# MoE expert overflow path: its position relative to the last expert chunk, and the PSUM tags its body uses

A Trainium2 kernel in Tile, reviewed for correctness before it was run.

## The reference

~~~python
import math
import jax, jax.numpy as jnp
from jax import lax
import numpy as np
import jax
import jax.numpy as jnp
D_MODEL = 1024
BATCH = 1
SEQ = 256
DEPTH = 2
N_HEADS = 16
HEAD_DIM = D_MODEL // N_HEADS
CONV_WIDTH = 31
D_FF = ((8 * D_MODEL // 3) + 127) // 128 * 128
N_EXPERTS = 8
TOP_K = 2
Q_BLOCK = 128
EPS = 1e-6
N_A_LAYERS = (DEPTH + 1) // 2
N_B_LAYERS = DEPTH - N_A_LAYERS
N_DENSE = (DEPTH + 1) // 2
N_MOE = DEPTH // 2
FORGET_BIAS_MEAN = 2.0
def rms_norm(x, g):
    xf = x.astype(jnp.float32)
    y = xf * lax.rsqrt(jnp.mean(xf * xf, axis=-1, keepdims=True) + EPS)
    return (y * g.astype(jnp.float32)).astype(x.dtype)
def layer_norm(x, g, b):
    xf = x.astype(jnp.float32)
    mu = jnp.mean(xf, axis=-1, keepdims=True)
    var = jnp.mean(jnp.square(xf - mu), axis=-1, keepdims=True)
    y = (xf - mu) * lax.rsqrt(var + EPS)
    return (y * g.astype(jnp.float32) + b.astype(jnp.float32)).astype(x.dtype)
def conformer_conv(h, w_in, b_in, w_dw, b_dw, ln_g, ln_b, w_out, b_out):
    u = h @ w_in + b_in
    a, gate = jnp.split(u, 2, axis=-1)
    u = a * jax.nn.sigmoid(gate)
    u = lax.conv_general_dilated(
        u, w_dw[:, None, :].astype(u.dtype),
        window_strides=(1,), padding=[(CONV_WIDTH - 1, 0)],
        dimension_numbers=("NWC", "WIO", "NWC"),
        feature_group_count=D_MODEL) + b_dw
    u = layer_norm(u, ln_g, ln_b)
    u = jax.nn.silu(u)
    return u @ w_out + b_out
def swiglu(h, w_gate, w_up, w_down):
    return (jax.nn.silu(h @ w_gate) * (h @ w_up)) @ w_down
def moe_swiglu(h, router_w, router_b, w_gate, w_up, w_down):
    logits = (h @ router_w + router_b).astype(jnp.float32)
    top_vals, top_idx = lax.top_k(logits, TOP_K)
    top_p = jax.nn.softmax(top_vals, axis=-1)
    gates = jnp.sum(jax.nn.one_hot(top_idx, N_EXPERTS, dtype=jnp.float32) * top_p[..., None], axis=-2)
    gates = gates.astype(h.dtype)
    out = jnp.zeros_like(h)
    for e in range(N_EXPERTS):
        out = out + gates[..., e:e + 1] * swiglu(h, w_gate[e], w_up[e], w_down[e])
    return out
def shared_kv(x, kv_norm, w_kvf, b_f):
    bsz, seq, _ = x.shape
    hn = rms_norm(x, kv_norm)
    proj = hn @ w_kvf
    k = proj[..., :D_MODEL].reshape(bsz, seq, N_HEADS, HEAD_DIM)
    v = proj[..., D_MODEL:2 * D_MODEL].reshape(bsz, seq, N_HEADS, HEAD_DIM)
    f_logit = proj[..., 2 * D_MODEL:].astype(jnp.float32) + b_f.astype(jnp.float32)
    logf_cum = jnp.cumsum(jax.nn.log_sigmoid(f_logit), axis=1)
    return k, v, jnp.transpose(logf_cum, (0, 2, 1))
def forgetting_attention(q, k, v, logf_cum):
    seq = q.shape[1]
    scale = HEAD_DIM ** -0.5
    qf = q.astype(jnp.float32)
    kf = k.astype(jnp.float32)
    outs = []
    for blk in range(seq // Q_BLOCK):
        q0 = blk * Q_BLOCK
        q1 = q0 + Q_BLOCK
        s = jnp.einsum("bqhd,bkhd->bhqk", qf[:, q0:q1], kf[:, :q1]) * scale
        s = s + logf_cum[:, :, q0:q1, None] - logf_cum[:, :, None, :q1]
        mask = (q0 + jnp.arange(Q_BLOCK))[:, None] >= jnp.arange(q1)[None, :]
        s = jnp.where(mask, s, -jnp.inf)
        p = jax.nn.softmax(s, axis=-1).astype(v.dtype)
        outs.append(jnp.einsum("bhqk,bkhd->bqhd", p, v[:, :q1]))
    return jnp.concatenate(outs, axis=1)
def first_inputs(seed: int = 0) -> dict:
    key = jax.random.key(seed)
    ks = jax.random.split(key, 32)
    f32 = jnp.float32
    def w(k, shape, fan_in):
        return jax.random.normal(k, shape, f32) * (fan_in ** -0.5)
    def gain(k, shape):
        return 1.0 + 0.02 * jax.random.normal(k, shape, f32)
    def bias(k, shape, scale=0.02):
        return scale * jax.random.normal(k, shape, f32)
    D = D_MODEL
    return {
        "x": jax.random.normal(ks[0], (BATCH, SEQ, D), f32),
        "mix_norm": gain(ks[1], (DEPTH, D)),
        "ffn_norm": gain(ks[2], (DEPTH, D)),
        "conv_w_in": w(ks[3], (N_A_LAYERS, D, 2 * D), D),
        "conv_b_in": bias(ks[4], (N_A_LAYERS, 2 * D)),
        "conv_w_dw": w(ks[5], (N_A_LAYERS, CONV_WIDTH, D), CONV_WIDTH),
        "conv_b_dw": bias(ks[6], (N_A_LAYERS, D)),
        "conv_ln_g": gain(ks[7], (N_A_LAYERS, D)),
        "conv_ln_b": bias(ks[8], (N_A_LAYERS, D)),
        "conv_w_out": w(ks[9], (N_A_LAYERS, D, D), D),
        "conv_b_out": bias(ks[10], (N_A_LAYERS, D)),
        "kv_norm": gain(ks[11], (D,)),
        "w_kvf": w(ks[12], (D, 2 * D + N_HEADS), D),
        "b_f": FORGET_BIAS_MEAN + 0.5 * jax.random.normal(ks[13], (N_HEADS,), f32),
        "w_q": w(ks[14], (N_B_LAYERS, D, D), D),
        "w_o": w(ks[15], (N_B_LAYERS, D, D), D),
        "ffn_w_gate": w(ks[16], (N_DENSE, D, D_FF), D),
        "ffn_w_up": w(ks[17], (N_DENSE, D, D_FF), D),
        "ffn_w_down": w(ks[18], (N_DENSE, D_FF, D), D_FF),
        "router_w": w(ks[19], (N_MOE, D, N_EXPERTS), D),
        "router_b": bias(ks[20], (N_MOE, N_EXPERTS), 0.01),
        "moe_w_gate": w(ks[21], (N_MOE, N_EXPERTS, D, D_FF), D),
        "moe_w_up": w(ks[22], (N_MOE, N_EXPERTS, D, D_FF), D),
        "moe_w_down": w(ks[23], (N_MOE, N_EXPERTS, D_FF, D), D_FF),
        "final_norm": gain(ks[24], (D,)),
    }
def first_block(x, mix_norm, ffn_norm, conv_w_in, conv_b_in, conv_w_dw, conv_b_dw, conv_ln_g, conv_ln_b,
              conv_w_out, conv_b_out, kv_norm, w_kvf, b_f, w_q, w_o, ffn_w_gate, ffn_w_up, ffn_w_down,
              router_w, router_b, moe_w_gate, moe_w_up, moe_w_down, final_norm):
    bsz, seq, _ = x.shape
    a_i = b_i = d_i = m_i = 0
    k = v = logf_cum = None
    for layer in range(DEPTH):
        h = rms_norm(x, mix_norm[layer])
        if layer < N_A_LAYERS:
            x = x + conformer_conv(h, conv_w_in[a_i], conv_b_in[a_i], conv_w_dw[a_i], conv_b_dw[a_i],
                                   conv_ln_g[a_i], conv_ln_b[a_i], conv_w_out[a_i], conv_b_out[a_i])
            a_i += 1
        else:
            if k is None:
                k, v, logf_cum = shared_kv(x, kv_norm, w_kvf, b_f)
            q = (h @ w_q[b_i]).reshape(bsz, seq, N_HEADS, HEAD_DIM)
            o = forgetting_attention(q, k, v, logf_cum).reshape(bsz, seq, D_MODEL)
            x = x + o @ w_o[b_i]
            b_i += 1
        h = rms_norm(x, ffn_norm[layer])
        if layer % 2 == 0:
            x = x + swiglu(h, ffn_w_gate[d_i], ffn_w_up[d_i], ffn_w_down[d_i])
            d_i += 1
        else:
            x = x + moe_swiglu(h, router_w[m_i], router_b[m_i], moe_w_gate[m_i], moe_w_up[m_i], moe_w_down[m_i])
            m_i += 1
    return rms_norm(x, final_norm)
N_MIXERS = 2
N_POOL_LAYERS = (DEPTH + 1) // 2
N_ATTN_LAYERS = DEPTH // 2
POOL_WINDOWS = (2, 4, 8, 16)
N_POOL_GROUPS = len(POOL_WINDOWS)
POOL_GC = D_MODEL // N_POOL_GROUPS
HEAD_DIM_2 = 64
N_HEADS_2 = D_MODEL // HEAD_DIM_2
N_KV_HEADS = 4
N_GROUPS = N_HEADS_2 // N_KV_HEADS
WINDOW = 128
BLOCK = 128
QKV_DIM = (N_HEADS_2 + 2 * N_KV_HEADS) * HEAD_DIM_2
D_FF_2 = 2816
CONV_W = 3
RMS_EPS = 1e-6
def rms_norm_2(x, g):
    xf = x.astype(jnp.float32)
    y = xf * lax.rsqrt(jnp.mean(xf * xf, axis=-1, keepdims=True) + RMS_EPS)
    return (y * g.astype(jnp.float32)).astype(x.dtype)
def alibi_slopes(n_heads):
    h = jnp.arange(1, n_heads + 1, dtype=jnp.float32)
    return jnp.exp2(-8.0 / n_heads * h)
def pool_mixer(h, w, b, scale):
    B, S, D = h.shape
    hf = h.astype(jnp.float32)
    csum = jnp.cumsum(hf, axis=1)
    t1 = jnp.arange(1, S + 1)
    outs = []
    for gi, win in enumerate(POOL_WINDOWS):
        sl = slice(gi * POOL_GC, (gi + 1) * POOL_GC)
        c = csum[..., sl]
        lo = jnp.pad(c, ((0, 0), (win, 0), (0, 0)))[:, :S]
        count = jnp.minimum(t1, win).astype(jnp.float32)
        mean = (c - lo) / count[None, :, None]
        outs.append(mean - hf[..., sl])
    p = jnp.stack(outs, axis=2).astype(h.dtype)
    y = jnp.einsum('bsgc,gcd->bsgd', p, w) + b
    return y.reshape(B, S, D) * scale
def swa_sink_attention(h, w_qkv, b_qkv, sinks, w_o):
    B, S, _ = h.shape
    nb = S // BLOCK
    qkv = h @ w_qkv + b_qkv
    q = qkv[..., :N_HEADS_2 * HEAD_DIM_2].reshape(B, nb, BLOCK, N_KV_HEADS, N_GROUPS, HEAD_DIM_2)
    k = qkv[..., N_HEADS_2 * HEAD_DIM_2:(N_HEADS_2 + N_KV_HEADS) * HEAD_DIM_2].reshape(B, S, N_KV_HEADS, HEAD_DIM_2)
    v = qkv[..., (N_HEADS_2 + N_KV_HEADS) * HEAD_DIM_2:].reshape(B, S, N_KV_HEADS, HEAD_DIM_2)
    def band(t):
        tp = jnp.pad(t, ((0, 0), (BLOCK, 0), (0, 0), (0, 0)))[:, :S]
        prev = tp.reshape(B, nb, BLOCK, N_KV_HEADS, HEAD_DIM_2)
        cur = t.reshape(B, nb, BLOCK, N_KV_HEADS, HEAD_DIM_2)
        return jnp.concatenate([prev, cur], axis=2)
    kb, vb = band(k), band(v)
    scores = jnp.einsum('bnqkgd,bnskd->bnkgqs', q, kb).astype(jnp.float32) * (HEAD_DIM_2 ** -0.5)
    qi = jnp.arange(BLOCK)[:, None]
    kj = jnp.arange(2 * BLOCK)[None, :]
    dist = qi + BLOCK - kj
    key_pos = jnp.arange(nb)[:, None] * BLOCK - BLOCK + jnp.arange(2 * BLOCK)[None, :]
    mask = ((dist >= 0) & (dist < WINDOW))[None] & (key_pos >= 0)[:, None, :]
    slopes = alibi_slopes(N_HEADS_2).reshape(N_KV_HEADS, N_GROUPS)
    bias = -slopes[:, :, None, None] * dist.astype(jnp.float32)[None, None]
    scores = jnp.where(mask[None, :, None, None], scores + bias, -jnp.inf)
    sink = sinks.astype(jnp.float32).reshape(N_KV_HEADS, N_GROUPS)[None, None, :, :, None, None]
    m = jnp.maximum(jnp.max(scores, axis=-1, keepdims=True), sink)
    p = jnp.exp(scores - m)
    denom = jnp.sum(p, axis=-1, keepdims=True) + jnp.exp(sink - m)
    probs = (p / denom).astype(v.dtype)
    o = jnp.einsum('bnkgqs,bnskd->bnqkgd', probs, vb).reshape(B, S, N_HEADS_2 * HEAD_DIM_2)
    return o @ w_o
def conv_glu_ffn(h, w_in, conv_w, conv_b, w_out):
    u = h @ w_in
    c = lax.conv_general_dilated(
        u, conv_w[:, None, :].astype(u.dtype), window_strides=(1,),
        padding=[(CONV_W - 1, 0)], dimension_numbers=('NWC', 'WIO', 'NWC'),
        feature_group_count=2 * D_FF_2) + conv_b
    a, g = c[..., :D_FF_2], c[..., D_FF_2:]
    return (a * jax.nn.silu(g)) @ w_out
def second_inputs(seed: int = 0) -> dict:
    key = jax.random.key(seed)
    ks = jax.random.split(key, 16)
    f32 = jnp.float32
    nrm = lambda k, shape, s: jax.random.normal(k, shape, f32) * s
    return {
        "x": nrm(ks[0], (BATCH, SEQ, D_MODEL), 1.0),
        "pool_w": nrm(ks[1], (N_POOL_LAYERS, N_POOL_GROUPS, POOL_GC, POOL_GC), POOL_GC ** -0.5),
        "pool_b": nrm(ks[2], (N_POOL_LAYERS, N_POOL_GROUPS, POOL_GC), 0.02),
        "pool_scale": 1.0 + nrm(ks[3], (N_POOL_LAYERS, D_MODEL), 0.05),
        "attn_w_qkv": nrm(ks[4], (N_ATTN_LAYERS, D_MODEL, QKV_DIM), D_MODEL ** -0.5),
        "attn_b_qkv": nrm(ks[5], (N_ATTN_LAYERS, QKV_DIM), 0.02),
        "attn_sinks": nrm(ks[6], (N_ATTN_LAYERS, N_HEADS_2), 0.5),
        "attn_w_o": nrm(ks[7], (N_ATTN_LAYERS, N_HEADS_2 * HEAD_DIM_2, D_MODEL), (N_HEADS_2 * HEAD_DIM_2) ** -0.5),
        "norm_mix": 1.0 + nrm(ks[8], (DEPTH, D_MODEL), 0.05),
        "norm_ffn": 1.0 + nrm(ks[9], (DEPTH, D_MODEL), 0.05),
        "ffn_w_in": nrm(ks[10], (DEPTH, D_MODEL, 2 * D_FF_2), D_MODEL ** -0.5),
        "ffn_conv_w": nrm(ks[11], (DEPTH, CONV_W, 2 * D_FF_2), CONV_W ** -0.5),
        "ffn_conv_b": nrm(ks[12], (DEPTH, 2 * D_FF_2), 0.02),
        "ffn_w_out": nrm(ks[13], (DEPTH, D_FF_2, D_MODEL), D_FF_2 ** -0.5),
        "norm_f": 1.0 + nrm(ks[14], (D_MODEL,), 0.05),
    }
def second_block(x, pool_w, pool_b, pool_scale, attn_w_qkv, attn_b_qkv, attn_sinks, attn_w_o,
              norm_mix, norm_ffn, ffn_w_in, ffn_conv_w, ffn_conv_b, ffn_w_out, norm_f):
    h = x
    for i in range(DEPTH):
        hn = rms_norm_2(h, norm_mix[i])
        j = i // N_MIXERS
        if i % N_MIXERS == 0:
            mix = pool_mixer(hn, pool_w[j], pool_b[j], pool_scale[j])
        else:
            mix = swa_sink_attention(hn, attn_w_qkv[j], attn_b_qkv[j], attn_sinks[j], attn_w_o[j])
        h = h + mix
        hn = rms_norm_2(h, norm_ffn[i])
        h = h + conv_glu_ffn(hn, ffn_w_in[i], ffn_conv_w[i], ffn_conv_b[i], ffn_w_out[i])
    return rms_norm_2(h, norm_f)
def setup_inputs(seed=0):
    out = dict(first_inputs(seed))
    for name, value in second_inputs(seed + 1).items():
        if name != "x":
            out[name + "_2"] = value
    return out
def reference(
    x, mix_norm, ffn_norm, conv_w_in, conv_b_in, conv_w_dw, conv_b_dw, conv_ln_g, conv_ln_b,
    conv_w_out, conv_b_out, kv_norm, w_kvf, b_f, w_q, w_o, ffn_w_gate, ffn_w_up, ffn_w_down,
    router_w, router_b, moe_w_gate, moe_w_up, moe_w_down, final_norm, pool_w_2, pool_b_2,
    pool_scale_2, attn_w_qkv_2, attn_b_qkv_2, attn_sinks_2, attn_w_o_2, norm_mix_2, norm_ffn_2,
    ffn_w_in_2, ffn_conv_w_2, ffn_conv_b_2, ffn_w_out_2, norm_f_2,
):
    x = first_block(
        x, mix_norm, ffn_norm, conv_w_in, conv_b_in, conv_w_dw, conv_b_dw, conv_ln_g, conv_ln_b,
        conv_w_out, conv_b_out, kv_norm, w_kvf, b_f, w_q, w_o, ffn_w_gate, ffn_w_up, ffn_w_down,
        router_w, router_b, moe_w_gate, moe_w_up, moe_w_down, final_norm,
    )
    return second_block(
        x, pool_w_2, pool_b_2, pool_scale_2, attn_w_qkv_2, attn_b_qkv_2, attn_sinks_2,
        attn_w_o_2, norm_mix_2, norm_ffn_2, ffn_w_in_2, ffn_conv_w_2, ffn_conv_b_2, ffn_w_out_2,
        norm_f_2,
    )
_drawn_inputs = setup_inputs
def setup_inputs(seed=0):
    import zlib
    import numpy as np
    out = dict(_drawn_inputs(seed))
    spreads = {}
    factors = {'pool_b_2': 2.817, 'attn_b_qkv_2': 4.136, 'ffn_conv_b_2': 3.291}
    for name, (base, spread) in spreads.items():
        noise = np.random.default_rng([zlib.crc32(name.encode()), seed]).standard_normal(out[name].shape)
        drawn = base * np.exp(spread * noise) if base else spread * noise
        out[name] = jnp.asarray(drawn.astype(out[name].dtype))
    for name, factor in factors.items():
        out[name] = (out[name] * factor).astype(out[name].dtype)
    return out
~~~

## The kernel before

This version deadlocked:

~~~text
DeadlockException: Deadlock detected!
Tile sg_10656 (needed by I-10542, BassTileConditionalBlock from kernel.py::1507) is waiting for a slot of tag 'sg' (without tag= or offset=, a tile's tag is its name) of pool 'wk' (bufs=2); only 1 of that tag's slots is held (by sg_10508), but this control-flow block can't start until as many are free as its body uses.
If the tiles on a line above must be live at the same time, raise bufs= for their tag or give some of them another tag.
  line 1738, in kernel: with _tile.TileContext(nc) as tc:
~~~

Parts that the change does not touch are left out, as marked.

~~~python
import numpy as np
import concourse.bass as bass
import concourse.tile as tile
from concourse import mybir
F32 = mybir.dt.float32
F32R = mybir.dt.float32r
I32 = mybir.dt.int32
AF = mybir.ActivationFunctionType
ALU = mybir.AluOpType
AX = mybir.AxisListType
PSUM = bass.MemoryType.PSUM
P = 128
S = 256
D = 1024
NT = D // P
FF = 2816
NP_FF = FF // 256
EPS = 1e-6
NEG = -1.0e30
NE = 8
EXP_UNITS = 33
TAPS = 31
HEAD_SCALE = 0.125
PE_TAPS = (0, 0, 7, 15)
ACT_TAPS = (9, 14, 11, 9)
AHEAD = ((9, 14), (10, 11), (3, 4))
RAW_BUFS = 6
HIGH_BUFS = 4
LOW_BUFS = 3
VECS = ["gm0", "gf0", "gkv", "gm1", "gf1", "gfin", "hm0", "hf0", "hm1", "hf1", "hfin"]
CONST_A = [(n, 8) for n in VECS] + [
    ("cbin", 16), ("cwdw", 8 * TAPS), ("cbdw", 8), ("lng", 8), ("lnb", 8), ("cbo", 8),
    ("ident", 128), ("one", 128)]
CONST_B = [("pb", 8), ("psc", 8), ("bq", 8), ("bk", 2), ("sink", 16),
# ... lines 35 to 37 left out
CONST_C = [("bv", 256), ("dist", 384)]
# ... lines 39 to 44 left out
OFF_A, NA = offsets(CONST_A)
OFF_B, NB = offsets(CONST_B)
OFF_C, NC = offsets(CONST_C)
QPERM = [h for i in range(4) for h in (i, 4 + i)] + [h for i in range(4) for h in (8 + i, 12 + i)]
# ... lines 49 to 99 left out
PLAN = unit_plan()
# ... lines 101 to 113 left out
BAND = -1
# ... lines 115 to 175 left out
BANDS = (0, 258, 518, 782, 1054)
# ... lines 177 to 184 left out
def shape_constants():
# ... lines 186 to 196 left out
    out["lt8"] = np.tile((e[None, :] < e[:, None]).reshape(1, 64), (P, 2))
# ... lines 198 to 231 left out
def pack(I):
    I = {k: np.asarray(v) for k, v in I.items()}
# ... lines 234 to 236 left out
class Stream:
# ... lines 238 to 244 left out
    def load(self, room=None):
# ... lines 246 to 249 left out
        if t is None:
            t = self.rawp.tile([P, 2048], F32, name="raw")
# ... lines 252 to 259 left out
    def load_halves(self, between):
        for i in range(2):
            self.raw[i] = self.rawp.tile([P, 2048], F32, name="raw")
# ... lines 263 to 282 left out
    def h(self, most=9):
        while most and self.nh < min(len(self.order), self.pos + HIGH_BUFS + self.over):
            i = self.nh
            if i not in self.native:
# ... lines 287 to 290 left out
                self.hi[i] = own() if own else self.hp.tile([P, 2048], F32R, name="wh")
                self.nc.scalar.activation(out=self.hi[i], in_=self.raw[i], func=AF.Copy)
            self.nh += 1
    def l(self, most=9):
        while most and self.nl < min(self.nh, self.pos + LOW_BUFS + self.over):
            i = self.nl
            if i not in self.native:
# ... lines 298 to 300 left out
                t = self.lo[i] = own() if own else self.lp.tile([P, 2048], F32R, name="wl")
# ... lines 302 to 322 left out
ALL = ("conv", "ffn", "att", "moe", "pool", "ffa", "at2", "ffb")
# ... lines 324 to 327 left out
class Builder:
    def __init__(self, tc, A, phases, ctx):
# ... lines 330 to 332 left out
        self.cp = ep(tc.tile_pool(name="consts", bufs=1))
        self.rawp = ep(tc.tile_pool(name="rawp", bufs=RAW_BUFS))
        self.hp = ep(tc.tile_pool(name="hp", bufs=HIGH_BUFS))
        self.lp = ep(tc.tile_pool(name="lp", bufs=LOW_BUFS))
        self.b8 = ep(tc.tile_pool(name="b8", bufs=6))
        self.wk = ep(tc.tile_pool(name="wk", bufs=2))
        self.sm = ep(tc.tile_pool(name="sm", bufs=3))
        self.dram = ep(tc.tile_pool(name="dram", bufs=1, space=bass.MemoryType.DRAM))
        self.ps = ep(tc.tile_pool(name="ps", bufs=4, space=PSUM))
        ep(tc.manual_schedule())
        self.x = self.cp.tile([P, NT, S], F32, name="x")
        self.ca = self.cp.tile([P, NA], F32, name="ca")
        self.cb = self.cp.tile([P, NB], F32, name="cb")
# ... lines 346 to 360 left out
        self.identr = self.cp.tile([P, P], F32R, name="identr")
        self.cmaskr = self.cp.tile([P, P], F32R, name="cmaskr")
        self.dummy = self.cp.tile([P, 1], F32, name="dummy")
# ... lines 364 to 377 left out
    def big(self, dt, name):
        return self.b8.tile([P, 2048], dt, name=name, tag="b8")
    def bank(self, tag, dt=F32):
        return self.ps.tile([P, 512], dt, name="ps_" + tag, tag=tag)
# ... lines 382 to 391 left out
    def unit_B(self, tag, xs, fresh=False):
        if fresh:
            return self.units_fresh(tag, xs, 1)[0]
        H, L = self.st.cur()
# ... lines 396 to 419 left out
    def unit_down(self, acc, acts, first, last, tiles=range(NT)):
        units = [self.st.cur(i) for i in range(len(acts))]
        for j in tiles:
            o = acc[j // 2][:, (j % 2) * S:(j % 2 + 1) * S]
            for i, (xh, xl) in enumerate(acts):
                H, L = units[i]
# ... lines 426 to 430 left out
    def unit_down_rows(self, acc, acts, last, ts=range(2)):
        units = [self.st.cur(i) for i in range(len(acts))]
        for t in ts:
            for q in range(2):
                for i, (xh, xl) in enumerate(acts):
                    H, L = units[i]
# ... lines 437 to 446 left out
    def parts(self):
        t = self.wk.tile([P, 1024], F32R, name="parts", tag="y4", bufs=3)
# ... lines 449 to 472 left out
    def rstd(self, ss):
        v = self.sm.tile([P, 2], F32, name="v")
# ... lines 475 to 478 left out
    def rsqrt(self, v, n=2):
        nc = self.nc
        yi = self.sm.tile([P, n], I32, name="yi", tag="yi%d" % n)
        nc.vector.tensor_scalar(yi, v.bitcast(I32), 1, None, op0=ALU.logical_shift_right)
        y = self.sm.tile([P, n], F32, name="y0", tag="y0%d" % n)
# ... lines 484 to 487 left out
    def rsqrt_act(self, v, n=2):
        nc = self.nc
        w = self.sm.tile([P, n], F32, name="rv", tag="yi%d" % n)
        nc.vector.reciprocal(out=w, in_=v)
        y = self.sm.tile([P, n], F32, name="y0", tag="y0%d" % n)
        nc.scalar.activation(out=y, in_=w, func=AF.Sqrt)
        return self.newton(v, y, n)
    def newton(self, v, y, n):
        nc = self.nc
        a = self.sm.tile([P, n], F32, name="na", tag="na%d" % n)
        nc.vector.tensor_tensor(out=a, in0=y, in1=y, op=ALU.mult)
        b = self.sm.tile([P, n], F32, name="nb", tag="nb%d" % n)
        nc.vector.scalar_tensor_tensor(b, a, -0.5, v, op0=ALU.mult, op1=ALU.mult)
        y2 = self.sm.tile([P, n], F32, name="ny", tag="ny%d" % n)
# ... lines 502 to 510 left out
    def bcast_out(self, ps, name="rb"):
        rb = self.wk.tile([P, S], F32, name=name, tag="rb")
# ... lines 513 to 518 left out
    def square(self, b):
        sq = self.wk.tile([P, 512], F32, name="sq", tag="w1", bufs=4)
# ... lines 521 to 567 left out
    def conv(self):
        nc, st = self.nc, self.st
        W = TAPS - 1 + S
# ... lines 571 to 614 left out
        def glu(p, gps, aps, up, m):
            w = slice(m * S, (m + 1) * S)
            t = self.wk.tile([P, S], F32, name="gs")
            g, a = gps[:, w], aps[:, w]
            if p == 0:
                nc.vector.tensor_tensor(out=t, in0=g, in1=rb, op=ALU.mult)
                a = self.wk.tile([P, S], F32, name="us")
# ... lines 622 to 626 left out
        def tap_act(p, up, i):
            k = PE_TAPS[p] + i
            d = self.rows(cc, p) if i == 0 else self.wk.tile([P, 512], F32, name="pr", tag=("sg", "us")[i % 2])
# ... lines 630 to 651 left out
        def padded():
            up = self.wk.tile([P, 2 * W], F32, name="up", tag="w1", bufs=4)
# ... lines 654 to 665 left out
        def squares(b):
            sq[b] = self.wk.tile([P, 512], F32, name="csq", tag="y4", bufs=3)
# ... lines 668 to 730 left out
        mean = self.sm.tile([P, 2], F32, name="mu")
# ... lines 732 to 758 left out
        for col, t in ((0, self.rows(cc, 3)), (4, sq[3])):
            half = self.wk.tile([P, S], F32, name="half", tag="rb")
# ... lines 761 to 765 left out
        d = self.sm.tile([P, 2], F32, name="dmu")
        nc.vector.tensor_scalar(d, ss[:, 0:4:2], 1.0 / D, None, op0=ALU.mult)
        v = self.sm.tile([P, 2], F32, name="v")
        nc.vector.tensor_scalar(v, ss[:, 4:8:2], 1.0 / D, EPS, op0=ALU.mult, op1=ALU.add)
        d2 = self.sm.tile([P, 2], F32, name="dmu2")
# ... lines 771 to 806 left out
    def ffn(self, xs, total, conv=None, rows=None, pair=False):
# ... lines 808 to 810 left out
        def scaled(ps, name):
            t = self.wk.tile([P, 512], F32, name=name)
# ... lines 813 to 816 left out
        def convolved(ps, tile0, name):
            W = S + 2
            up = self.wk.tile([P, 2 * W], F32, name="cu", tag="w1", bufs=4)
# ... lines 820 to 822 left out
            o = self.wk.tile([P, 512], F32, name=name)
# ... lines 824 to 836 left out
        def gate_out(p, gps):
            t = scaled(gps, "gs") if conv is None else convolved(gps, 22 + 2 * p, "gs")
            sg = self.wk.tile([P, 512], F32, name="sg")
# ... lines 840 to 842 left out
        for p in range(NP_FF):
# ... lines 844 to 866 left out
            nc.vector.tensor_tensor(out=u, in0=u, in1=sg, op=ALU.mult)
            ah, al = self.parts()
            nc.scalar.activation(out=ah, in_=u, func=AF.Copy)
            if len(pend) == 2:
                if acc is None:
# ... lines 872 to 879 left out
                st.h()
            nc.vector.tensor_tensor(out=al, in0=u, in1=ah.bitcast(F32), op=ALU.subtract)
            st.l()
            pend.append((ah, al))
        if rows:
            for t in range(2):
# ... lines 886 to 892 left out
    def unit_A(self, ps, xs, t, k0, nk, n, first, last):
        H, L = self.st.cur()
# ... lines 895 to 900 left out
    def gates_f(self, xs, rb, wfh, wfl):
# ... lines 902 to 907 left out
        z = self.wk.tile([16, S], F32, name="fz", tag="w1", bufs=4)
        nc.vector.tensor_tensor(out=z, in0=ps[:16, :S], in1=rb[:16, :], op=ALU.mult)
        nc.vector.tensor_scalar(z, z, self.c("bf")[:16, :], None, op0=ALU.add)
        e = self.wk.tile([16, S], F32, name="fe", tag="w1", bufs=4)
# ... lines 912 to 916 left out
    def gates_cum_a(self, lt):
# ... lines 918 to 921 left out
        ls = self.sm.tile([P, 32], F32, name="fl", bufs=1)
        nc.vector.tensor_copy(out=ls, in_=ps[:, 0:32])
        return ls
    def gates_cum_b(self, ls):
# ... lines 926 to 933 left out
        cq = self.sm.tile([P, 32], F32, name="cq", bufs=1)
# ... lines 935 to 939 left out
        ct = self.wk.tile([16, S], F32, name="ct", tag="w1", bufs=4)
        nc.vector.tensor_copy(out=ct, in_=pt[:16, :S])
        dram = self.dram.tile([16, S], F32, name="cdram")
        nc.gpsimd.dma_start(out=dram, in_=ct)
        return cq, dram
    def gates_rows(self, dram, pair):
        t = self.wk.tile([P, 512], F32, name="ck", tag=("us", "sg")[pair % 2])
# ... lines 947 to 949 left out
    def att_scores(self, q, qo, kt, ko, g, bias, top, low, sinks=None):
# ... lines 951 to 960 left out
        def maxima(i):
            m = tops[i] = self.sm.tile([P, 2], F32, name="mx", bufs=4)
# ... lines 963 to 969 left out
        def quotients(i):
# ... lines 971 to 973 left out
            rd = self.sm.tile([P, 2], F32, name="rd", bufs=4)
# ... lines 975 to 992 left out
    def softmax_exp(self, s, nm, sink):
        nc = self.nc
        d = self.sm.tile([P, 2], F32, name="den", bufs=4)
# ... lines 996 to 1000 left out
        if sink is not None:
            es = self.sm.tile([P, 2], F32, name="es", bufs=4)
# ... lines 1003 to 1021 left out
    def att1(self, upd):
        nc, st = self.nc, self.st
        wfh = self.sm.tile([P, 128], F32R, name="wfh", bufs=1)
        wfl = self.sm.tile([P, 128], F32R, name="wfl", bufs=1)
# ... lines 1026 to 1069 left out
        def q_unit(g, tag):
            ps = self.unit_B("g", mx)
            st.adv()
            q = self.wk.tile([P, 512], F32, name="gs")
# ... lines 1074 to 1076 left out
        def bias(h, ps):
            for c0 in (0, S):
                self.mm(ps[:, c0:c0 + P], self.identr, self.cmaskr, False, True)
            s = self.wk.tile([P, 384], F32, name="s", tag="w1", bufs=4)
# ... lines 1081 to 1094 left out
    def att_core(self, order, q_unit, v_unit, scores, values):
        st = self.st
        q, ss, pts, os, acc = {}, {}, {}, {}, None
        for what in order:
# ... lines 1099 to 1112 left out
            elif what[0] == "t":
                pts[g] = []
                for i in range(4):
                    if i % 2 == 0:
                        pair = self.wk.tile([P, 768], F32, name="pt", tag="y4", bufs=3)
# ... lines 1118 to 1136 left out
    def router(self, upd, gather_start):
# ... lines 1138 to 1140 left out
        rw = self.sm.tile([P, 64], F32, name="rwg", bufs=1)
# ... lines 1142 to 1146 left out
        ss = self.sm.tile([P, 4], F32, name="ss", bufs=1)
        v = self.sm.tile([P, 2], F32, name="v")
        for b in range(4):
# ... lines 1150 to 1161 left out
            for t in range(2):
                sq = self.wk.tile([P, 512], F32, name="sq", tag="w1", bufs=4)
# ... lines 1164 to 1175 left out
        lg = self.sm.tile([P, 16], F32, name="lg", bufs=1)
# ... lines 1177 to 1189 left out
        sel = self.sm.tile([P, 16], F32, name="sel", bufs=1)
        gate = self.sm.tile([P, 16], F32, name="gate", bufs=1)
        c = self.wk.tile([P, 512], F32, name="cmp", tag="gs")
# ... lines 1193 to 1214 left out
        pos = self.sm.tile([P, 16], F32, name="pos", bufs=1)
# ... lines 1216 to 1218 left out
        cnt = self.sm.tile([P, 9], I32, name="cnt", bufs=1)
        nc.vector.tensor_copy(out=cnt[:, 0:8], in_=cps[:, 0:8])
        nc.vector.tensor_reduce(out=cnt[:, 8:9], in_=cps[:, 0:8], op=ALU.max, axis=AX.X)
        self.cnt = cnt
        def gates():
            for t in range(2):
                l = lg[:, 8 * t:8 * t + 8]
                nm = self.sm.tile([P, 1], F32, name="rm", bufs=2)
                nc.vector.tensor_reduce(out=nm, in_=l, op=ALU.max, axis=AX.X, negate=True)
                ex = self.sm.tile([P, 8], F32, name="ex", bufs=2)
                nc.scalar.activation(out=ex, in_=l, func=AF.Exp, bias=nm)
                d = self.sm.tile([P, 1], F32, name="rden", bufs=2)
                nc.vector.scalar_tensor_tensor(ex, ex, 1.0, sel[:, 8 * t:8 * t + 8], op0=ALU.mult, op1=ALU.mult,
                                               accum_out=d)
                rd = self.sm.tile([P, 1], F32, name="rrd", bufs=2)
                nc.vector.reciprocal(out=rd, in_=d)
                nc.vector.tensor_scalar(gate[:, 8 * t:8 * t + 8], ex, rd, None, op0=ALU.mult)
        return hh, hl, sel, gate, pos, gates
    def moe(self, upd):
        nc, st = self.nc, self.st
        iota = self.c("iota")
        xg = {}
        def gather_start(p, sel, pos):
            m = self.wk.tile([P, 512], F32R, name="selm", tag="us")
            for t in range(2):
                for i in range(2):
                    e = 8 * t + 2 * p + i
                    nc.vector.tensor_scalar(m[:, t * S + i * P:t * S + i * P + P], iota, pos[:, e:e + 1],
                                            sel[:, e:e + 1], op0=ALU.is_equal, op1=ALU.mult)
            xg[p] = (self.big(F32R, "xgh"), self.big(F32R, "xgl"), m)
        def gather_mm(p, b, ps, which):
            m = xg[p][2]
            for i in which:
                for jj in range(2):
                    j = 2 * b + jj
                    for t in range(2):
                        self.mm(ps[:, jj * S:(jj + 1) * S], (hh, hl)[i][:, 1024 * t + j * P:1024 * t + j * P + P],
                                m[:, t * S:(t + 1) * S], i + jj + t == 0, i + t == 2)
        def gather_out(p, b, ps):
            h, l, _m = xg[p]
            for jj in range(2):
                j = 2 * b + jj
                w, o, g = slice(j * S, (j + 1) * S), ps[:, jj * S:(jj + 1) * S], self.c("gf1", j, 1)
                nc.scalar.activation(out=h[:, w], in_=o, func=AF.Copy, scale=g)
                nc.vector.scalar_tensor_tensor(l[:, w], o, g, h[:, w].bitcast(F32), op0=ALU.mult, op1=ALU.subtract)
        def gather_step(p, b):
            ps = self.bank("acc")
            gather_mm(p, b, ps, (0, 1))
            gather_out(p, b, ps)
        def gates_pos(e):
            sg = self.wk.tile([P, S], F32, name="sgt", tag="w1", bufs=4)
            for t in range(2):
                c = 8 * t + e
                nc.vector.tensor_scalar(sg[:, t * P:(t + 1) * P], iota, pos[:, c:c + 1], gate[:, c:c + 1],
                                        op0=ALU.is_equal, op1=ALU.mult)
            return sg
        def gates_T(sg):
            ps = self.bank("acc")
            for t in range(2):
                nc.tensor.transpose(ps[:, t * P:(t + 1) * P], sg[:, t * P:(t + 1) * P], self.ident)
            g = self.sm.tile([P, 1], F32, name="gsl", bufs=2)
            o = self.wk.tile([P, S], F32R, name="selT", tag="rb")
            nc.scalar.activation(out=sg, in_=ps[:, :S], func=AF.Copy, accum_out=g)
            nc.vector.tensor_scalar(o, ps[:, :S], 0.0, None, op0=ALU.is_gt)
            return o, g
        def outputs(yps, g):
            h = self.wk.tile([P, 1024], F32R, name="yh", tag="y4", bufs=3)
            ls = []
            for q in range(2):
                w = slice(512 * q, 512 * q + 512)
                l = self.wk.tile([P, 512], F32R, name="yl", tag="w1", bufs=4)
                nc.scalar.activation(out=h[:, w], in_=yps[q], func=AF.Copy, scale=g)
                nc.vector.scalar_tensor_tensor(l, yps[q], g, h[:, w].bitcast(F32), op0=ALU.mult, op1=ALU.subtract)
                ls.append(l)
            return h, ls
        def scatter_mm(y, selT, b):
            ps = self.bank("acc")
            h, ls = y
            for jj in range(2):
                j = 2 * b + jj
                o = ps[:, jj * S:(jj + 1) * S]
                self.mm(o, h[:, j * P:(j + 1) * P], selT, True, False)
                self.mm(o, ls[j // 4][:, (j % 4) * P:(j % 4 + 1) * P], selT, False, True)
            return ps
        def scatter(y, selT):
            for b in range(4):
                self.plus(self.x2(b), scatter_mm(y, selT, b))
        def unit_rows(ps, xh, xl, e):
            for u in range(2):
                H, L = st.cur()
                for k in range(4):
                    kk = u * 4 + k
                    a = slice(kk * S + (e % 2) * P, kk * S + (e % 2) * P + P)
                    w = slice(k * 512, (k + 1) * 512)
                    self.mm3(ps, xh[:, a], xl[:, a], H[:, w], L[:, w], kk == 0, kk == NT - 1)
                st.adv()
                if u == 0:
                    st.h()
                    st.l()
        hh, hl, sel, gate, pos, gates = self.router(upd, gather_start)
        for q in range(2):
            ps = [self.bank("acc") for _ in range(2)]
            for i in range(2):
                for b in range(2):
                    gather_mm(0, 2 * q + b, ps[b], (i,))
                    if i:
                        gather_out(0, 2 * q + b, ps[b])
        st.h()
        st.l()
        seq = [(e, c) for e in range(NE) for c in range(6)]
        act = None
        yps = None
        todo = []
        def down(ah, al, e, c, ahead=True):
            nonlocal yps
            if c == 0:
                yps = [self.bank("acc") for _ in range(2)]
            nm = 4 if c < 5 else 2
            for u in range(nm // 2):
                H, L = st.cur()
                for mm in range(2):
                    m = 2 * u + mm
                    a = slice(m * P, (m + 1) * P)
                    first = c == 0 and m == 0
                    last = c == 5 and m == nm - 1
                    for q in range(2):
                        w = slice(mm * 1024 + q * 512, mm * 1024 + q * 512 + 512)
                        self.mm3(yps[q], ah[:, a], al[:, a], H[:, w], L[:, w], first, last)
                if ahead:
                    st.done()
                else:
                    st.adv()
                    if u == 0 and c < 5:
                        st.over = 1
                        st.h(1)
                        st.l(1)
            if c == 5:
                todo.append((outputs(yps, sgT[e][1]), sgT[e][0]))
        def transposed(a, n):
            ps = self.bank("acc")
            for m in range(n // P):
                nc.tensor.transpose(ps[:, m * P:(m + 1) * P], a[:, m * P:(m + 1) * P], self.ident)
            h, l = self.parts()
            self.split(ps[:, :n], h[:, :n], l[:, :n])
            return h, l
        sgT = {}
        for i, (e, c) in enumerate(seq):
            n = 512 if c < 5 else 256
            xh, xl, _m = xg[e // 2]
            gps = self.bank("g")
            unit_rows(gps, xh, xl, e)
            g = self.wk.tile([P, 512], F32, name="gs")
            nc.scalar.activation(out=g[:, :n], in_=gps[:, :n], func=AF.Silu)
            if act is not None:
                ah, al = transposed(*act)
            st.h()
            while todo:
                scatter(*todo.pop())
            st.l()
            if c == 4:
                sgp = gates_pos(e)
            if c == 5:
                sgT[e] = gates_T(sgp)
            if (e, c) == (0, 5):
                st.back()
            if e + 1 < NE:
                if e % 2 == 1:
                    if c == 0:
                        gather_start(e // 2 + 1, sel, pos)
                    if 1 <= c <= 4:
                        gather_step(e // 2 + 1, c - 1)
            if c < 5:
                ups = self.bank("g")
                unit_rows(ups, xh, xl, e)
                ups = ups[:, 0:n]
            else:
                ups = gps[:, n:2 * n]
            a = self.wk.tile([P, 512], F32, name="sg")
            nc.vector.tensor_tensor(out=a[:, :n], in0=ups, in1=g[:, :n], op=ALU.mult)
            st.h()
            st.l()
            if act is not None:
                down(ah, al, *seq[i - 1], ahead=i < len(seq) - 1)
            else:
                gates()
                self.pool_begin()
                self.pos2 = self.sm.tile([P, 16], F32, name="pos2", bufs=1)
                nc.vector.tensor_scalar(self.pos2, pos, -float(P), None, op0=ALU.add)
                self.most = nc.values_load(self.cnt[0:1, 8:9], min_val=0, max_val=S)
            act = (a, n)
        self.overflow(hh, hl, sel, gate, pos)
        ah, al = transposed(*act)
        st.h(1)
        st.l(1)
        down(ah, al, *seq[-1], ahead=False)
        self.junk(3)
        y, w = todo.pop()
        return self.last_scatter(lambda b: scatter_mm(y, w, b))
    def last_scatter(self, mm):
        pss = {}
        def begin(b):
            pss[b] = mm(b)
        def upd(b):
            if b not in pss:
                begin(b)
            self.plus(self.x2(b), pss[b])
        upd.begin = begin
        return upd
    def overflow(self, hh, hl, sel, gate, pos):
        nc, tc, ws = self.nc, self.tc, self.A["ws"]
        iota = self.c("iota")
        pos2 = self.pos2
        ci = self.cnt
        base = self.base["moe"]
        ow, used = [self.big(F32, "ow") for _ in range(2)], []
        def expert(e):
            m = self.wk.tile([P, S], F32R, name="selm", tag="us")
            sg = self.wk.tile([P, S], F32, name="sgt", tag="w1", bufs=4)
            for t in range(2):
                pc = pos2[:, bass.ds(e + 8 * t, 1)]
                nc.vector.tensor_scalar(m[:, t * P:(t + 1) * P], iota, pc, sel[:, bass.ds(e + 8 * t, 1)],
                                        op0=ALU.is_equal, op1=ALU.mult)
                nc.vector.tensor_scalar(sg[:, t * P:(t + 1) * P], iota, pc, gate[:, bass.ds(e + 8 * t, 1)],
                                        op0=ALU.is_equal, op1=ALU.mult)
            xg = self.wk.tile([P, 1024], F32, name="xg2", tag="y4", bufs=3)
            for q in range(2):
                ps = self.bank("g")
                for i in range(4):
                    j = 4 * q + i
                    n = 0
                    for t in range(2):
                        for h in (hh, hl):
                            self.mm(ps[:, i * P:(i + 1) * P], h[:, 1024 * t + j * P:1024 * t + j * P + P],
                                    m[:, t * P:(t + 1) * P], n == 0, n == 3)
                            n += 1
                for i in range(4):
                    j = 4 * q + i
                    nc.vector.tensor_scalar(xg[:, j * P:(j + 1) * P], ps[:, i * P:(i + 1) * P],
                                            self.c("gf1", j, 1), None, op0=ALU.mult)
            ps = self.bank("g")
            for t in range(2):
                nc.tensor.transpose(ps[:, t * P:(t + 1) * P], sg[:, t * P:(t + 1) * P], self.ident)
            sgT = self.wk.tile([P, S], F32, name="sgT", tag="rb")
            nc.vector.tensor_copy(out=sgT, in_=ps[:, :S])
            yps = [self.bank("g") for _ in range(2)]
            def unit(c, part):
                w = ow[len(used) % 2]
                used.append(w)
                src = ws[bass.ds(e * EXP_UNITS + (base + 6 * c + part), 1), :, :].rearrange("o p n -> (o p) n")
                nc.sync.dma_start(out=w, in_=src)
                return w
            for c in range(6):
                n = 512 if c < 5 else 256
                res = []
                for which in range(2 if c < 5 else 1):
                    ps = self.bank("g")
                    for u in range(2):
                        w = unit(c, which * 2 + u)
                        for k in range(4):
                            kk = u * 4 + k
                            self.mm(ps, xg[:, kk * P:(kk + 1) * P], w[:, k * 512:(k + 1) * 512],
                                    kk == 0, kk == NT - 1)
                    res.append(ps)
                up = res[1] if c < 5 else res[0][:, n:2 * n]
                g = self.wk.tile([P, 512], F32, name="gs")
                nc.scalar.activation(out=g[:, :n], in_=res[0][:, :n], func=AF.Silu)
                nc.vector.tensor_tensor(out=g[:, :n], in0=up, in1=g[:, :n], op=ALU.mult)
                ps = self.bank("g")
                for k in range(n // P):
                    nc.tensor.transpose(ps[:, k * P:(k + 1) * P], g[:, k * P:(k + 1) * P], self.ident)
                a = self.wk.tile([P, 512], F32, name="sg")
                nc.vector.tensor_copy(out=a[:, :n], in_=ps[:, :n])
                for u in range(n // S):
                    w = unit(c, (4 if c < 5 else 2) + u)
                    for k in range(2):
                        for q in range(2):
                            self.mm(yps[q], a[:, (2 * u + k) * P:(2 * u + k + 1) * P],
                                    w[:, k * 1024 + q * 512:k * 1024 + q * 512 + 512],
                                    c == 0 and u == 0 and k == 0, c == 5 and k == 1)
            y = self.wk.tile([P, 1024], F32, name="y", tag="y4", bufs=3)
            for q in range(2):
                nc.vector.tensor_copy(out=y[:, 512 * q:512 * q + 512], in_=yps[q])
            for b in range(4):
                ps = self.bank("g")
                for jj in range(2):
                    j = 2 * b + jj
                    self.mm(ps[:, jj * S:(jj + 1) * S], y[:, j * P:(j + 1) * P], sgT, True, True)
                nc.vector.tensor_tensor(out=self.x2(b), in0=self.x2(b), in1=ps, op=ALU.add)
        with tc.If(self.most > P):
            with tc.For_i(0, NE, 1) as e:
                n = nc.values_load(ci[0:1, bass.ds(e, 1)], min_val=0, max_val=S)
                with tc.If(n > P):
                    expert(e)
    def pool_begin(self):
        nc = self.nc
        self.gg = self.sm.tile([P, 8], F32, name="gg", bufs=1)
        self.og = self.sm.tile([P, 16], F32, name="og", bufs=1)
        self.pbs = self.sm.tile([P, 8], F32, name="pbs", bufs=1)
        nc.vector.tensor_tensor(out=self.gg, in0=self.c("gfin"), in1=self.c("hm0"), op=ALU.mult)
        nc.vector.tensor_tensor(out=self.pbs, in0=self.c("pb"), in1=self.c("psc"), op=ALU.mult)
        og = self.og.rearrange("p (j c) -> p j c", c=2)
        nc.vector.tensor_copy(out=og[:, :, 0], in_=self.one[:, 0:8])
        nc.vector.tensor_tensor(out=og[:, :, 1], in0=self.c("gfin"), in1=self.c("gfin"), op=ALU.mult)
    def pool(self, upd0):
        nc, st = self.nc, self.st
        if not hasattr(self, "gg"):
            self.pool_begin()
        band = st.cur()[0]
        H, L = st.cur(1)
        xh, xl = self.big(F32R, "xh"), self.big(F32R, "xl")
        ss = self.bank("acc")
        zps, sqs = [], []
        def squares(b):
            for m in range(2):
                j = 2 * b + m
                for t in range(2):
                    self.mm(ss[:, 2 * t:2 * t + 2], sqs[b][:, m * S + t * P:m * S + t * P + P],
                            self.og[:, 2 * j:2 * j + 2], j + t == 0, j == NT - 1)
        def mixed(b):
            ps = self.bank("g")
            for t in range(2):
                for k in range(2):
                    a = slice((2 * b + k) * S + t * P, (2 * b + k) * S + t * P + P)
                    w = slice((2 * b + k) * 256, (2 * b + k) * 256 + 256)
                    self.mm3(ps[:, t * S:(t + 1) * S], xh[:, a], xl[:, a], H[:, w], L[:, w], k == 0, k == 1)
            zps.append(ps)
        def lows(b):
            for j in (2 * b, 2 * b + 1):
                w = slice(j * S, (j + 1) * S)
                nc.vector.scalar_tensor_tensor(xl[:, w], self.x[:, j, :], self.gg[:, j:j + 1],
                                               xh[:, w].bitcast(F32), op0=ALU.mult, op1=ALU.subtract)
        st.over = 2
        if upd0 is not None:
            for i in range(3):
                upd0.begin(i)
        for b in range(4):
            if upd0 is not None:
                upd0(b)
            for j in (2 * b, 2 * b + 1):
                nc.scalar.activation(out=xh[:, j * S:(j + 1) * S], in_=self.x[:, j, :], func=AF.Copy,
                                     scale=self.gg[:, j:j + 1])
            sqs.append(self.square(b))
            if b:
                lows(b - 1)
            squares(b)
            if b == 0 and upd0 is not None:
                upd0.begin(3)
            if b == 1:
                mixed(0)
        lows(3)
        st.h(1)
        st.l(1)
        v = self.sm.tile([P, 4], F32, name="vv")
        nc.vector.tensor_scalar(v[:, 0:2], ss[:, 0:4:2], 1.0 / D, EPS, op0=ALU.mult, op1=ALU.add)
        nc.vector.tensor_scalar(v[:, 2:4], ss[:, 1:4:2], 1.0 / D, None, op0=ALU.mult)
        nc.vector.scalar_tensor_tensor(v[:, 2:4], v[:, 0:2], EPS, v[:, 2:4], op0=ALU.mult, op1=ALU.add)
        r = self.rsqrt(v, 4)
        for b in (1, 2, 3):
            mixed(b)
        z = self.big(F32, "z")
        outs = []
        rps = self.bcast_mm(r, "acc")
        def evict(b):
            for t in range(2):
                o, i = z[:, (2 * b + t) * S:(2 * b + t + 1) * S], zps[b][:, t * S:(t + 1) * S]
                if t:
                    nc.vector.tensor_scalar(o, i, r[:, 2 + t:3 + t], None, op0=ALU.mult)
                else:
                    nc.scalar.activation(out=o, in_=i, func=AF.Copy, scale=r[:, 2 + t:3 + t])
        def normed(b):
            for j in (2 * b, 2 * b + 1):
                nc.vector.scalar_tensor_tensor(self.x[:, j, :], self.x[:, j, :], self.c("gfin", j, 1), rb1,
                                               op0=ALU.mult, op1=ALU.mult)
        for b in (0, 1):
            evict(b)
        rb1 = self.bcast_out(rps)
        normed(0)
        for b in (2, 3):
            evict(b)
        for b in range(4):
            ps = self.bank("acc")
            c, n = BANDS[b], P + (2 << b)
            for m in range(2):
                f = 2 * b * S + m * P
                self.mm(ps[:, m * S:m * S + n], z[:, f:f + P], band[:, c:c + n], m == 0, False)
                self.mm(ps[:, m * S + P:(m + 1) * S], z[:, f + S:f + S + P], band[:, c + n:c + n + P], False, True)
            outs.append(ps)
        st.over = 0
        st.adv()
        st.adv()
        mix = {}
        def mixer(b):
            mix[b] = self.wk.tile([P, 512], F32, name="mix", tag="y4", bufs=3)
            for m in range(2):
                j = 2 * b + m
                nc.scalar.activation(out=mix[b][:, m * S:(m + 1) * S], in_=outs[b][:, m * S:(m + 1) * S],
                                     func=AF.Identity, scale=self.c("psc", j, 1), bias=self.pbs[:, j:j + 1])
        def upd(b):
            if b < 3:
                mixer(b + 1)
            if b:
                normed(b)
            self.plus(self.x2(b), mix[b])
        mixer(0)
        return upd
    def att2(self, upd):
        nc, st = self.nc, self.st
        self.cc = self.big(F32, "cc")
        nc.sync.dma_start(out=self.cc[:, 0:NC], in_=self.A["cc"][:, 0:NC])
        xs, total = self.residual(upd, "hm1")
        kt = self.big(F32, "kt")
        v = self.big(F32, "v")
        v3 = v[:, 0:512].rearrange("p (t n) -> p t n", t=2)
        bq8 = self.sm.tile([P, 8], F32, name="bq8", bufs=1)
        nc.vector.tensor_scalar(bq8, self.c("bq"), HEAD_SCALE, None, op0=ALU.mult)
        ps = self.unit_B("g", xs, True)
        st.adv()
        r = self.stats(total)
        st.l()
        rb = []
        def bcast():
            rb.append(self.bcast(r))
            self.scaled_rows(ps, kt[:, 0:512], rb[0])
            for m in range(2):
                o = kt[:, m * S:(m + 1) * S]
                nc.scalar.activation(out=o, in_=o, func=AF.Identity, bias=self.c("bk", m, 1))
        def v_unit():
            ps = self.bank("acc")
            for t in range(2):
                self.unit_A(ps[:, t * S:(t + 1) * S], xs, t, 0, NT, 256, True, True)
            st.adv()
            for t in range(2):
                nc.vector.scalar_tensor_tensor(v3[:, t, :], ps[:, t * S:(t + 1) * S], r[:, t:t + 1], self.c("bv"),
                                               op0=ALU.mult, op1=ALU.add)
        def q_unit(u, tag):
# ... lines 1654 to 1657 left out
            q = self.wk.tile([P, 512], F32, name="gs")
# ... lines 1659 to 1666 left out
        def bias(i, ps):
            h = QPERM[i]
            slope = 2.0 ** (-8.0 / 16 * (h + 1))
            s = self.wk.tile([P, 384], F32, name="s", tag="w1", bufs=4)
            nc.vector.scalar_tensor_tensor(s, dist, -slope, ps[:, 0:384], op0=ALU.mult, op1=ALU.add)
            return s
        def top(i, m):
            nm = self.sm.tile([P, 2], F32, name="nm", bufs=4)
# ... lines 1675 to 1682 left out
    def final(self, t, acc):
        nc = self.nc
        ss = self.sm.tile([P, 2], F32, name="mu")
        if t == 0:
            self.table(AF.Sqrt)
        for q in range(2):
            sq = self.wk.tile([P, 512], F32, name="sq", tag="w1", bufs=4)
            nc.scalar.activation(out=sq, in_=acc[q], func=AF.Square, accum_out=ss[:, q:q + 1])
        v = self.sm.tile([P, 2], F32, name="v")
# ... lines 1692 to 1694 left out
        for q in range(2):
            o = self.wk.tile([P, 512], F32, name="o", tag=("us", "sg")[q])
# ... lines 1697 to 1728 left out
def kernel(**inputs):
# ... lines 1730 to 1734 left out
    A = {n: nc.dram_tensor(n, a.shape, mybir.dt.from_np(a.dtype), kind="ExternalInput").ap()
         for n, a in arrays.items()}
    A["out"] = nc.dram_tensor("out", (S, D), F32, kind="ExternalOutput").ap()
# ... lines 1738 to 1742 left out
~~~

## The change

The overflow path reprocesses tokens beyond the first 128 of an expert, inside a runtime conditional and a loop over experts. The change transposes and splits the last activation chunk before that conditional, so the `sg` tile in `act` is free when the block begins. Inside the body, the gathered-input banks, the gate-transpose bank and the two output accumulators move to the `acc` tag. The `g` tag then serves the gate, up, transpose and scatter banks.

~~~diff
--- before.py
+++ after.py
@@ -1405,10 +1405,10 @@
                 self.pos2 = self.sm.tile([P, 16], F32, name="pos2", bufs=1)
                 nc.vector.tensor_scalar(self.pos2, pos, -float(P), None, op0=ALU.add)
                 self.most = nc.values_load(self.cnt[0:1, 8:9], min_val=0, max_val=S)
             act = (a, n)
+        ah, al = transposed(*act)
         self.overflow(hh, hl, sel, gate, pos)
-        ah, al = transposed(*act)
         st.h(1)
         st.l(1)
         down(ah, al, *seq[-1], ahead=False)
         self.junk(3)
@@ -1441,9 +1441,9 @@
                 nc.vector.tensor_scalar(sg[:, t * P:(t + 1) * P], iota, pc, gate[:, bass.ds(e + 8 * t, 1)],
                                         op0=ALU.is_equal, op1=ALU.mult)
             xg = self.wk.tile([P, 1024], F32, name="xg2", tag="y4", bufs=3)
             for q in range(2):
-                ps = self.bank("g")
+                ps = self.bank("acc")
                 for i in range(4):
                     j = 4 * q + i
                     n = 0
                     for t in range(2):
@@ -1454,14 +1454,14 @@
                 for i in range(4):
                     j = 4 * q + i
                     nc.vector.tensor_scalar(xg[:, j * P:(j + 1) * P], ps[:, i * P:(i + 1) * P],
                                             self.c("gf1", j, 1), None, op0=ALU.mult)
-            ps = self.bank("g")
+            ps = self.bank("acc")
             for t in range(2):
                 nc.tensor.transpose(ps[:, t * P:(t + 1) * P], sg[:, t * P:(t + 1) * P], self.ident)
             sgT = self.wk.tile([P, S], F32, name="sgT", tag="rb")
             nc.vector.tensor_copy(out=sgT, in_=ps[:, :S])
-            yps = [self.bank("g") for _ in range(2)]
+            yps = [self.bank("acc") for _ in range(2)]
             def unit(c, part):
                 w = ow[len(used) % 2]
                 used.append(w)
                 src = ws[bass.ds(e * EXP_UNITS + (base + 6 * c + part), 1), :, :].rearrange("o p n -> (o p) n")
~~~

## The check

The check is the build for the chip, then a run in the instruction-level simulator with its race detector on. The run must end, and the outputs must be finite and agree with the reference within bounds. The ways it can end:

A. it passes
B. a data race: two accesses to the same memory (SBUF, PSUM or DRAM) that nothing orders, a PSUM bank conflict among them
C. a semaphore race: a wait that different increments can meet, or an increment or clear that is not ordered with a wait and can change what the wait sees
D. deadlock or hang: instructions wait on each other for ever, whether the build finds the cycle, the simulator stops, or the run times out
E. NaN or inf turns up in an output or on the way
F. wrong values: finite, but they differ from the reference by more than the check allows
G. a read of memory that was never written or still holds another tile's data, or an access out of bounds
H. the build refuses the kernel: no space, an operand or instruction that the hardware rules do not allow, or a check of the builder such as low-precision accumulation
I. the chip stops the program with an error

## The review, before the run

The risk lies in which slots are held when the conditional block is reached. The earlier failure shows the rule: the block starts only when as many slots of each tag are free as its body uses. It also shows how the body is counted. The body makes six `sg` tiles, one per `c`, and only one is live at a time: PE reads chunk `c` before it computes chunk `c+1`. With one of two `sg` slots held, the block was still refused. The count is therefore not the smallest live set; it appears to be every slot the rotation touches, up to `bufs`.

**wk tags at the block**
- `sg`: `ah, al = transposed(*act)` now precedes `self.overflow(...)`, so the last reader of `a` is done. Both slots are free and the body takes two. The old deadlock is closed.
- `y4`, bufs=3: `self.parts()` now holds one slot across the block for `down`. The body makes two tiles, `xg2` and `y`, so 1 + 2 = 3. It fits exactly.
- `rb`, bufs=2: `sgT[7]` holds one until the last scatter and the body makes one. It fits.
- `gs`: the last `g` is consumed by the product into `a`. Both slots are free.
- `us` and `w1`: `selm` and `sgt` need one each, and earlier users are finished.
- `b8`, bufs=6: `hh`, `hl` and two `ow` tiles are needed. The two `pw` tiles of the pool unit, made before the block, add two more.

**PSUM**

The `ps` pool has bufs=4, and tags `g` and `acc` at four each fill the eight banks.

For `g`, the last `gps` is released once `a` is written, so four are free. The body can use all four.

For `acc`, the outer `yps = [self.bank("acc") for _ in range(2)]` is allocated in `down` at `c == 0` of expert 7. It accumulates through `c == 5`. That final `down(ah, al, *seq[-1], ahead=False)` stands after `self.overflow`, so two of four `acc` slots are held at the block. They cannot be released until code after the block has run. The bank used by `transposed` is free once `self.split` has read it, which leaves two free slots.

The body now makes five `acc` tiles: `ps` for `q=0`, `ps` for `q=1`, `ps` for the `sg` transposes, and two inner `yps`. A strict liveness argument could serve these with two slots: the first pair is evacuated into `xg`, the third bank into `sgT`, and inner `yps` is first written later. By the counting that refused `sg`, however, five tiles over four buffers use four slots. Even a count that lets releases lag reaches three, because `q=0`, `q=1` and the transposes follow one another closely. Three or four is more than two.

The outer `yps` needs the block to finish, and the block needs the outer `yps` to be released. Leaving these banks on `g` would have avoided this, since all four `g` slots are free and the peak there is inner `yps` plus two `res`, which is four. This is the least trusted place.

**Other points**
- Data order: `ah` and `al` are written before the block and read after it, and the body does not touch them. Dependency tracking orders them.
- Accumulation: the outer `yps` group stays open across the block, but inner groups would sit in other banks. The PSUM page of the Trainium skill says a clearing first matmul affects only its own bank and quadrants, so the partial sums would survive.
- Shapes: the last chunk has `n = 256`, and `transposed` fills only that part of `h` and `l`. `down` at `c == 5` reads `nm = 2` blocks, which matches.
- Numerics: arithmetic and operand dtypes are unchanged. The average load is 256·2/8 = 64 tokens per expert, so `self.most > P` is probably false. The build must schedule the body regardless.
- Semaphores: none are hand-written here.

If the block's demand for `acc` is only its true live peak of two, the build goes through and the outputs should match. The `sg` message argues against that reading.

Chances: A 20%, B 1%, C 1%, D 73%, E 1%, F 1%, G 1%, H 1%, I 1%.

Forecast: D

## The result

The version deadlocked.

~~~text
DeadlockException: Deadlock detected!
Tile ps_acc_10583 (needed by I-10548, BassTileConditionalBlock from kernel.py::1507) is waiting for a slot of tag 'acc' of pool 'ps' (bufs=4); only 2 of that tag's slots are held (by ps_acc_10049, ps_acc_10050), but this control-flow block can't start until as many are free as its body uses.
If the tiles on a line above must be live at the same time, raise bufs= for their tag or give some of them another tag.
  line 1738, in kernel: with _tile.TileContext(nc) as tc:
~~~

## The repair

A later version passed the same check. Against the failing version:

~~~diff
--- before.py
+++ after.py
@@ -1436,37 +1436,37 @@
             sg = self.wk.tile([P, S], F32, name="sgt", tag="w1", bufs=4)
             for t in range(2):
                 pc = pos2[:, bass.ds(e + 8 * t, 1)]
                 nc.vector.tensor_scalar(m[:, t * P:(t + 1) * P], iota, pc, sel[:, bass.ds(e + 8 * t, 1)],
                                         op0=ALU.is_equal, op1=ALU.mult)
                 nc.vector.tensor_scalar(sg[:, t * P:(t + 1) * P], iota, pc, gate[:, bass.ds(e + 8 * t, 1)],
                                         op0=ALU.is_equal, op1=ALU.mult)
             xg = self.wk.tile([P, 1024], F32, name="xg2", tag="y4", bufs=3)
             for q in range(2):
-                ps = self.bank("acc")
+                ps = self.bank("g")
                 for i in range(4):
                     j = 4 * q + i
                     n = 0
                     for t in range(2):
                         for h in (hh, hl):
                             self.mm(ps[:, i * P:(i + 1) * P], h[:, 1024 * t + j * P:1024 * t + j * P + P],
                                     m[:, t * P:(t + 1) * P], n == 0, n == 3)
                             n += 1
                 for i in range(4):
                     j = 4 * q + i
                     nc.vector.tensor_scalar(xg[:, j * P:(j + 1) * P], ps[:, i * P:(i + 1) * P],
                                             self.c("gf1", j, 1), None, op0=ALU.mult)
-            ps = self.bank("acc")
+            ps = self.bank("g")
             for t in range(2):
                 nc.tensor.transpose(ps[:, t * P:(t + 1) * P], sg[:, t * P:(t + 1) * P], self.ident)
             sgT = self.wk.tile([P, S], F32, name="sgT", tag="rb")
             nc.vector.tensor_copy(out=sgT, in_=ps[:, :S])
-            yps = [self.bank("acc") for _ in range(2)]
+            yps = [self.bank("g") for _ in range(2)]
             def unit(c, part):
                 w = ow[len(used) % 2]
                 used.append(w)
                 src = ws[bass.ds(e * EXP_UNITS + (base + 6 * c + part), 1), :, :].rearrange("o p n -> (o p) n")
                 nc.sync.dma_start(out=w, in_=src)
                 return w
             for c in range(6):
                 n = 512 if c < 5 else 256
                 res = []
~~~

## Which parts matter

Each of these was run through the same check:

- only the part of the repair at lines 1445 to 1445 (from `ps = self.bank("acc")`) of the failing version: deadlocked, as before
- only the part of the repair at lines 1458 to 1458 (from `ps = self.bank("acc")`) of the failing version: deadlocked, as before
- only the part of the repair at lines 1463 to 1463 (from `yps = [self.bank("acc") for _ in range(2)]`) of the failing version: deadlocked, as before
- the repair without its part at lines 1445 to 1445 (from `ps = self.bank("acc")`) of the failing version: passed the check
- the repair without its part at lines 1458 to 1458 (from `ps = self.bank("acc")`) of the failing version: passed the check
- the repair without its part at lines 1463 to 1463 (from `yps = [self.bank("acc") for _ in range(2)]`) of the failing version: passed the check

## Why

**The fault.** Three allocations in `expert` were moved to tag `acc`, while two `acc` slots are held across the conditional block that contains them.

**Holder and waiter, in code order.** The outer accumulators come first. `down` runs `yps = [self.bank("acc") for _ in range(2)]` at `c == 0`, and the pair accumulates until `c == 5`. For the last expert they are allocated inside the main loop. Next comes `self.overflow(hh, hl, sel, gate, pos)`, whose `with tc.If(self.most > P):` is at line 1507, the block named in the message. Only after that comes `down(ah, al, *seq[-1], ahead=False)`, whose `outputs(yps, ...)` reads the pair for the last time.

The block therefore waits for `acc` slots, and their holders are released by code that stands behind the block. The two holders the message names, `ps_acc_10049` and `ps_acc_10050`, have consecutive numbers. That fits this pair, and no other `acc` tile visible in the code is still needed there.

**The arithmetic.** The pool has `bufs=4`. Two slots are held, so two are free. The body makes two `acc` tiles in the `for q in range(2)` loop, one for the gate transposes and two for the inner `yps`, five in all. The block does not start until as many slots are free as its body uses.

**What the part runs decide.** The parts contribute 2 tiles (line 1445), 1 (line 1458) and 2 (line 1463).

- Only 1445 repaired leaves 3 tiles on `acc`: deadlock.
- Only 1458 repaired leaves 4: deadlock.
- Only 1463 repaired leaves 3: deadlock.
- The repair without 1445 leaves 2: pass.
- The repair without 1458 leaves 1: pass.
- The repair without 1463 leaves 2: pass.

The boundary lies between two and three tiles, and two is the number of free slots. So no single line of the repair is necessary and none is sufficient. Any two of the three parts are enough.

The runs also show that the demand is not the live peak in code order. With only 1463 repaired, the three remaining tiles are each evacuated before the next is filled, a peak of one, and the block was still refused. Counting the body's tiles, presumably capped at `bufs`, fits every run.

**Cure or silence.** The repair is a cure. The body asks for no `acc` slot, and tag `g` can serve it because the last `gps` is finished once `a` is written. Moving the banks to `acc` had eased nothing on `g` by this count, since the gate, up, transpose and scatter banks still take more than four `g` tiles in the body.

**What has nothing to do with it.** The other edit, `ah, al = transposed(*act)` before `self.overflow`, stays in the passing version. It freed the `sg` slot behind the earlier deadlock, and the new message no longer names `sg`.

**Not settled.** The exact counting rule above three tiles is not shown: three, four or five would all be refused. The last `down` reads nothing that the visible body writes, so no data dependency is seen to hold it back. The builder's failure to run it earlier fits `tc.manual_schedule()` keeping code order, but that rule is not shown. Placing the last `down` before `self.overflow` might also have freed the pair; not run. Whether the body executes on the check's inputs is not shown either.

## On a chip

No program reaches the chip, because the build itself stops with the deadlock over slots; this rests on the tool's message. Whether the body with its five `acc` tiles could have run in two `acc` banks, as its live peak in code order suggests, is shown by nothing.

## The review in hindsight

The forecast was right. The deciding step was placing the outer `yps` on both sides of the block: "That final `down(ah, al, *seq[-1], ahead=False)` stands after `self.overflow`, so two of four `acc` slots are held at the block." The tool's message gives the same two held slots.

The second sound step was taking the counting rule from the earlier `sg` message instead of from liveness. The part runs bear this out: three tiles that are live one after another were refused with two slots free. The remark that leaving the banks on `g` "would have avoided this" is the repair that passed, and the `y4` count of 1 + 2 = 3 also held.

One step is thinner than it sounds: "The outer `yps` needs the block to finish". The visible code shows no data dependency of the last `down` on the block. What appears to keep it behind is its place in the code, which the review did name, under `ep(tc.manual_schedule())` in the builder, which it did not mention.

## What to carry to other kernels

When a runtime conditional block stands inside an open accumulation and `tc.manual_schedule()` keeps code order, count for each tag the slots held by tiles whose last use comes after the block, and subtract them from `bufs`. For a tag of which the body uses no tile made outside it, compare the rest with the number of tiles of that tag the block's body makes, taken as `bufs` where it is larger, and not merely with how many are live at once: here two tiles passed and three were refused with two slots free, while the six `sg` tiles passed with both of their two slots free. After moving allocations from one tag to another, repeat that count for the new tag.
